# A change to a kernel

A Trainium2 kernel in Tile for eight cores. Each change is traced through the code before it is run; then its result is given, and at the end why.

## The inputs

From the reference program:

~~~python
D_MODEL = 1024
BATCH = 1
SEQ = 256
DEPTH = 2
ATTN_HEADS = 8
ATTN_HEAD_DIM = 64
ATTN_WIDTH = ATTN_HEADS * ATTN_HEAD_DIM
POOL_WINDOWS = (2, 4, 8, 16)
POOL_GROUPS = len(POOL_WINDOWS)
POOL_GROUP_DIM = 64
POOL_WIDTH = POOL_GROUPS * POOL_GROUP_DIM
SSM_GROUPS = 16
SSM_GROUP_DIM = 16
SSM_STATE = 64
SSM_WIDTH = SSM_GROUPS * SSM_GROUP_DIM
MIX_WIDTH = ATTN_WIDTH + POOL_WIDTH + SSM_WIDTH
Q_BLOCK = 128
Q_OFF = 0
K_OFF = Q_OFF + ATTN_WIDTH
V_OFF = K_OFF + ATTN_WIDTH
F_OFF = V_OFF + ATTN_WIDTH
P_OFF = F_OFF + ATTN_HEADS
S_OFF = P_OFF + POOL_WIDTH
N_IN = S_OFF + SSM_WIDTH
FFN_DIM = 2816
N_EXPERTS = 8
TOP_K = 2
EXPERT_DIM = 3584
N_DENSE = (DEPTH + 1) // 2
N_MOE = DEPTH // 2
RMS_EPS = 1e-6
DT_MIN = 1e-3
DT_MAX = 1e-1
NEG_INF = -1e30
kernel_name = "hybrid_fox_pool_s5_moe_trunk"
~~~

The reference program's inputs, by name, type and shape, before any split over the cores:

~~~text
x: bfloat16 [1, 256, 1024]
norm_mix_pre: bfloat16 [2, 1024]
norm_mix_post: bfloat16 [2, 1024]
norm_ffn_pre: bfloat16 [2, 1024]
norm_ffn_post: bfloat16 [2, 1024]
w_in: bfloat16 [2, 1024, 2056]
b_forget: bfloat16 [2, 8]
pool_w: bfloat16 [2, 4, 64, 64]
pool_scale: bfloat16 [2, 256]
ssm_a_re: bfloat16 [2, 16, 64]
ssm_a_im: bfloat16 [2, 16, 64]
ssm_b_re: bfloat16 [2, 16, 64, 16]
ssm_b_im: bfloat16 [2, 16, 64, 16]
ssm_c_re: bfloat16 [2, 16, 16, 64]
ssm_c_im: bfloat16 [2, 16, 16, 64]
ssm_d: bfloat16 [2, 16, 16]
ssm_log_dt: bfloat16 [2, 16]
ssm_w_glu: bfloat16 [2, 256, 256]
ssm_b_glu: bfloat16 [2, 256]
branch_norm_attn: bfloat16 [2, 512]
branch_norm_pool: bfloat16 [2, 256]
branch_norm_ssm: bfloat16 [2, 256]
w_out: bfloat16 [2, 1024, 1024]
ffn_w_gate: bfloat16 [1, 1024, 2816]
ffn_w_up: bfloat16 [1, 1024, 2816]
ffn_w_down: bfloat16 [1, 2816, 1024]
moe_router: bfloat16 [1, 1024, 8]
moe_w_gate: bfloat16 [1, 8, 1024, 3584]
moe_w_up: bfloat16 [1, 8, 1024, 3584]
moe_w_down: bfloat16 [1, 8, 3584, 1024]
~~~

## The kernel

This version passes the check below. Parts that the changes do not touch are left out, as marked.

~~~python
from contextlib import ExitStack
import ml_dtypes
import numpy as np
import concourse.bass as bass
from concourse import mybir
from concourse.kernels.custom_comms.mesh import tile_mesh_allgather_device, tile_mesh_alltoall_device
BF = mybir.dt.bfloat16
F16 = mybir.dt.float16
F32 = mybir.dt.float32
ACT = mybir.ActivationFunctionType
ALU = mybir.AluOpType
AX = mybir.AxisListType
GROUPS = [list(range(8))]
EIGHT = ("core_a", "core_b", "hbm")
EPS = 1e-6
MAGIC = 12582912.0
ET = mybir.EngineType
LNEXP = "natural_log_exp_and_others"
SYNC = mybir.DependencyInfo(mybir.DependencyClass.Sync, mybir.DependencyReason.DATA)
def input_shard_spec():
    return {
        "x": (None, EIGHT, None),
        "b_forget": (None, EIGHT),
        "pool_scale": (None, EIGHT),
        "ssm_a_re": (None, EIGHT, None),
        "ssm_a_im": (None, EIGHT, None),
        "ssm_b_re": (None, EIGHT, None, None),
        "ssm_b_im": (None, EIGHT, None, None),
        "ssm_c_re": (None, EIGHT, None, None),
        "ssm_c_im": (None, EIGHT, None, None),
        "ssm_d": (None, EIGHT, None),
        "ssm_log_dt": (None, EIGHT),
        "ffn_w_gate": (None, None, EIGHT),
        "ffn_w_up": (None, None, EIGHT),
        "ffn_w_down": (None, EIGHT, None),
        "moe_w_gate": (None, EIGHT, None, None),
        "moe_w_up": (None, EIGHT, None, None),
        "moe_w_down": (None, EIGHT, None, None),
    }
def _const_bf16():
    p = np.arange(128)
    ident = np.eye(128)
    tri = (p[:, None] <= p[None, :]).astype(np.float64)
    mask = np.where(p[None, :] <= p[:, None], 0.0, -1e30)
    branch = np.where(p < 64, 0, np.where(p < 96, 1, 2))
    width = np.where(p < 64, 512.0, 256.0)
    bones = (branch[:, None] == branch[None, :]) / width[None, :]
    ones = np.ones((128, 128))
    return np.concatenate([ident, tri, ones, mask, bones, ones / 1024.0], axis=1).astype(ml_dtypes.bfloat16)
def _pool_tables():
    t = np.arange(256)
    out = []
    for w in (2, 4, 8, 16):
        cnt = np.minimum(t + 1.0, w)
        a = ((t[None, :] <= t[:, None]) & (t[None, :] > t[:, None] - w)) / cnt[:, None] - np.eye(256)
        at = a.T
        out.append(np.concatenate([at[:128, :], at[128:, 128:]], axis=1))
    return np.concatenate(out, axis=0).astype(np.float16)
def _core_tables():
    out = np.zeros((8, 128, 16), np.float32)
    for e in range(8):
        out[e, :, e] = 1.0
        out[e, :, 8:8 + e] = 1.0
    return out.reshape(8 * 128, 16)
def kernel(tc, ins, outs):
    nc = tc.nc
# ... lines 67 to 70 left out
    ci_d = nc.inline_tensor(
        np.concatenate([np.eye(128), np.broadcast_to(np.arange(264), (128, 264))], axis=1).astype(np.float32), name="cf32"
    )
    pid = nc.partition_id()
    with (
        tc.sbuf_pool(name="wts", bufs=1) as wp,
        tc.sbuf_pool(name="const", bufs=1) as cp,
        tc.sbuf_pool(name="act", bufs=1) as ap,
        tc.psum_pool(name="psum", bufs=1) as pp,
        tc.manual_schedule(engines={ET.PE, ET.Activation, ET.DVE, ET.SP, ET.Pool}),
    ):
        def psA():
            return pp.tile([128, 512], F32, tag="pa", bufs=4, name="pa")
        def psD():
            return pp.tile([128, 512], F32, tag="pd", bufs=4, name="pd")
        def zero_banks(tag):
            banks = [pp.tile([128, 512], F32, tag=tag, bufs=4, name="zb") for _ in range(4)]
            for t in banks:
                nc.vector.memset(t[:], 0.0)
            return banks
        class Carve:
            def __init__(self):
                self.t, self.off = ap.tile([128, 2944], F32, tag="S", name="scr"), 0
            def __call__(self, n, dtype):
                w = n if dtype == F32 else (n + 1) // 2
                w = (w + 7) // 8 * 8
                a = self.t[:, self.off:self.off + w]
                self.off += w
                assert self.off <= 2944, self.off
                return a if dtype == F32 else a.bitcast(dtype)
        in_flight = []
        def bulk(dst, src):
            d = nc.sync.dma_start(out=dst, in_=src)
            if len(in_flight) >= 4:
                tc.add_manual_dep(d.ins, in_flight[-4].ins.name, SYNC, reason="few bulk loads in flight")
            in_flight.append(d)
        def load_win(l, start):
            w = wp.tile([128, 8, 512], BF, tag="win", name="win")
            src = ins["w_in"][l].rearrange("(k p) n -> p k n", p=128)
            start(w[:, :, 264:296], src[:, :, bass.ds(pid * 32 + 1800, 32)])
            start(w[:, :, 256:257], src[:, :, bass.ds(pid + 1536, 1)])
            for dst, off in ((128, pid * 64 + 1024), (192, (pid // 2) * 64 + 1544), (0, pid * 64), (64, pid * 64 + 512)):
                start(w[:, :, dst:dst + 64], src[:, :, bass.ds(off, 64)])
            return w
        def load_wout(l):
            w = wp.tile([128, 8, 1024], BF, tag="wout", name="wout")
            src = ins["w_out"][l]
            for lo, hi, p0, p1 in ((0, 512, 0, 64), (512, 768, 64, 96), (768, 1024, 96, 128)):
                rows = src[lo:hi, :].rearrange("(r p) n -> p r n", p=p1 - p0)
                for h in range(4):
                    bulk(w[p0:p1, 2 * h:2 * h + 2, :], rows[:, 2 * h:2 * h + 2, :])
            return w
        def load_gu(c):
            pair = []
            for key in ("moe_w_gate", "moe_w_up"):
                w = wp.tile([128, 8, 512], BF, tag=f"{key}{c}", name=f"w{c}")
                src = ins[key][0, 0].rearrange("(k p) n -> p k n", p=128)
                for h in range(4):
                    bulk(w[:, 2 * h:2 * h + 2, :], src[:, 2 * h:2 * h + 2, 512 * c:512 * (c + 1)])
                pair.append(w)
            wgu.append(pair)
        wd_src = ins["moe_w_down"][0, 0].rearrange("(k p) n -> p k n", p=128)
        def load_wd(k0, n, tag):
            w = wp.tile([128, n, 1024], BF, tag=tag, name="wd")
            for k in range(n):
                bulk(w[:, k, :], wd_src[:, k0 + k, :])
            return [w[:, k] for k in range(n)]
        C0 = Carve()
        hall0 = ap.tile([128, 8, 256], F16, tag="h4", bufs=2, name="hall")
        first = ExitStack()
        cc0 = first.enter_context(tc.collective(replica_groups=GROUPS, shared_outs=[hall0[:]], sems=1))
        xraw = C0(1024, BF)[0:32, :]
        nc.sync.dma_start(out=xraw, in_=ins["x"][0])
        cb = cp.tile([128, 768], BF, name="cb")
        nc.scalar.dma_start(out=cb[:], in_=cb_d[:, :])
        prow = cp.tile([128, 128], BF, name="prow")
        nc.vector.memset(prow[:], 0.0)
        nc.scalar.dma_start(out=prow[0:16, :], in_=ins["norm_mix_pre"].rearrange("l (k p) -> (l k) p", p=128))
        sp = cp.tile([128, 2, 4], BF, name="sp")
        for n, key in enumerate(("ssm_a_re", "ssm_a_im")):
            nc.gpsimd.dma_start(out=sp[:, :, n:n + 1], in_=ins[key].rearrange("l g (p o) -> (g p) l o", o=1))
        for g in range(2):
            nc.gpsimd.dma_start(out=sp[64 * g:64 * g + 64, :, 2:3], in_=ins["ssm_log_dt"][:, g:g + 1].partition_broadcast(64))
        nc.gpsimd.dma_start(out=sp[:, :, 3:4], in_=ins["b_forget"][:, :].partition_broadcast(128))
        win = load_win(0, lambda d, s: nc.sync.dma_start(out=d, in_=s))
        ci = cp.tile([128, 392], F32, name="ci")
        nc.scalar.dma_start(out=ci[:], in_=ci_d[:, :])
        identb, tri256, maskb = cb[:, 0:128], cb[:, 128:384], cb[:, 384:512]
        bones, ones1k = cb[:, 512:640], cb[:, 640:768]
        onesb = cb[:, 256:384]
        identf, iota, iota1 = ci[:, 0:128], ci[:, 128:384], ci[:, 129:385]
        idh = cp.tile([128, 128], F16, name="idh")
        identh = idh[:]
        tab = wp.tile([128, 4096], F32, tag="tab", name="tab")
        wglu = tab[:, 0:2048].bitcast(BF).rearrange("p (l r n) -> p l r n", l=2, r=8)
        tab_at = [2048]
        def intab(n, dtype):
            w = n if dtype == F32 else n // 2
            a = tab[:, tab_at[0]:tab_at[0] + w]
            tab_at[0] += (w + 7) // 8 * 8
            assert tab_at[0] <= 4096
            return a if dtype == F32 else a.bitcast(dtype)
        braw = intab(128, BF).rearrange("p (l n h) -> p l n h", l=2, n=2)
        craw = intab(512, BF)[0:32].rearrange("p (l n h) -> p l n h", l=2, n=2)
        nc.vector.memset(braw, 0.0)
        nc.vector.memset(craw, 0.0)
        for n, sfx in enumerate(("re", "im")):
            for g in range(2):
# ... lines 179 to 182 left out
                nc.sync.dma_start(
                    out=craw[16 * g:16 * g + 16, :, n, 64 * g:64 * g + 64],
                    in_=ins["ssm_c_" + sfx][:, g].rearrange("l h p -> h l p"),
                )
        core = cp.tile([128, 16], F32, name="core")
        nc.sync.dma_start(out=core[:], in_=ce_d[bass.ds(pid * 128, 128), :])
        sd = cp.tile([128, 4], BF, name="sd")
        nc.sync.dma_start(out=sd[0:32, 0:2].unsqueeze(2), in_=ins["ssm_d"].rearrange("l g (h o) -> (g h) l o", o=1))
        nc.sync.dma_start(out=sd[64:96, 2:4].unsqueeze(2), in_=ins["pool_scale"].rearrange("l (p o) -> p l o", o=1))
        apool = intab(384, F16)
        nc.sync.dma_start(out=apool, in_=cp_d[bass.ds((pid // 2) * 128, 128), :])
        pw = cp.tile([64, 2, 32], BF, name="pw")
        for l in range(2):
            nc.sync.dma_start(
                out=pw[:, l, :],
                in_=ins["pool_w"][l].rearrange("g c d -> (g c) d")[bass.ds((pid // 2) * 64, 64), bass.ds((pid % 2) * 32, 32)],
            )
        for n, key in ((1, "norm_mix_post"), (2, "norm_ffn_pre"), (3, "norm_ffn_post")):
            nc.sync.dma_start(out=prow[n * 16:(n + 1) * 16, :], in_=ins[key].rearrange("l (k p) -> (l k) p", p=128))
        for l in range(2):
            nc.sync.dma_start(out=wglu[96:128, l], in_=ins["ssm_w_glu"][l].rearrange("(r p) n -> p r n", p=32))
        for key, off, w in (("branch_norm_attn", 0, 64), ("branch_norm_pool", 64, 32), ("branch_norm_ssm", 96, 32)):
            nc.sync.dma_start(out=prow[64:80, off:off + w], in_=ins[key].rearrange("l (r p) -> (l r) p", p=w))
        bglu = intab(512, BF)[96:97].rearrange("p (l n) -> p l n", l=2)
        nc.sync.dma_start(out=bglu, in_=ins["ssm_b_glu"][:, :].unsqueeze(0))
        router = cp.tile([128, 8, 9], BF, name="router")
        nc.sync.dma_start(out=router[:, :, 0:8], in_=ins["moe_router"][0].rearrange("(k p) e -> p k e", p=128))
        nc.sync.dma_start(
            out=router[:, :, 8:9], in_=ins["moe_router"][0].rearrange("(k p) e -> p k e", p=128)[:, :, bass.ds(pid, 1)]
        )
        wout = load_wout(0)
        ffn = wp.tile([128, 8704], BF, tag="ffnw", name="ffn")
        ffg = ffn[:, 0:2816].rearrange("p (k n) -> p k n", k=8)
        ffu = ffn[:, 2816:5632].rearrange("p (k n) -> p k n", k=8)
        ffd = ffn[:, 5632:8704].rearrange("p (k n) -> p k n", k=3)
        for dst, key in ((ffg, "ffn_w_gate"), (ffu, "ffn_w_up")):
            src = ins[key][0].rearrange("(k p) n -> p k n", p=128)
            for h in range(4):
                bulk(dst[:, 2 * h:2 * h + 2, :], src[:, 2 * h:2 * h + 2, :])
        for k in range(2):
            bulk(ffd[:, k, :], ins["ffn_w_down"][0, 128 * k:128 * k + 128])
        bulk(ffd[0:96, 2, :], ins["ffn_w_down"][0, 256:352])
        wgu = []
        for c in range(2):
            load_gu(c)
        xT = ap.tile([128, 8, 32], F32, name="xT")
        for k in range(8):
            if k % 4 == 0:
                pt = pp.tile([128, 4, 32], BF, tag="pa", bufs=4, name="ptx")
            nc.tensor.transpose(pt[:, k % 4, :], xraw[:, 128 * k:128 * (k + 1)], identb[0:32, 0:32])
            if k % 4 == 3:
                nc.vector.tensor_copy(out=xT[:, k - 3:k + 1, :], in_=pt[:])
        epst = cp.tile([128, 1], F32, name="epst")
        nc.vector.memset(epst[:], EPS)
        par = cp.tile([128, 128], F32, name="par")
        def load_par(lo, hi):
            ptp = pp.tile([128, 128], BF, tag="pa", bufs=4, name="ptp")
            nc.tensor.transpose(ptp[:, 0:hi - lo], prow[lo:hi, :], identb[lo:hi, lo:hi])
            nc.vector.tensor_copy(out=par[:, lo:hi], in_=ptp[:, 0:hi - lo])
        def gvec(n, l):
            return par[:, n * 16 + l * 8:n * 16 + l * 8 + 8]
        nc.scalar.preload_act_table_set(LNEXP)
        load_par(0, 16)
        def over_t(v):
            return v.unsqueeze(2).to_broadcast([v.shape[0], 8, 32])
        def over_k(v):
            return v.unsqueeze(1).to_broadcast([v.shape[0], 8, 32])
        def rstd_of(src3, lhsT):
            sq = ap.tile([128, 8, 32], BF, tag="sq", bufs=2, name="sq")
            nc.scalar.activation(out=sq[:], in_=src3, func=ACT.Square)
            ss = psA()
            for k in range(8):
                nc.tensor.matmul(ss[:, 0:32], lhsT, sq[:, k, :], start=(k == 0), stop=(k == 7))
            r = ap.tile([128, 32], F32, tag="rstd", bufs=2, name="rstd")
            nc.scalar.activation(out=r[:], in_=ss[:, 0:32], func=ACT.Ln, bias=epst[:, 0:1])
            nc.scalar.activation(out=r[:], in_=r[:], func=ACT.Exp, scale=-0.5)
            return r
        def scaled(src3, g, r, dtype, name):
            t = ap.tile([128, 8, 32], F32, tag="xg", bufs=1, name="xg")
            nc.vector.tensor_tensor(out=t[:], in0=src3, in1=over_t(g), op=ALU.mult)
            o = ap.tile([128, 8, 32], dtype, tag=name, bufs=1, name=name)
            nc.vector.tensor_tensor(out=o[:], in0=t[:], in1=over_k(r[:]), op=ALU.mult)
            return o
        def prenorm_gather(n, l):
            r = rstd_of(xT[:], ones1k)
            h = scaled(xT[:], gvec(n, l), r, F16, "hown")
            hall = ap.tile([128, 8, 256], F16, tag="h4", bufs=2, name="hall")
            tile_mesh_allgather_device(
                tc, hall[:].rearrange("p k (r t) -> p k r t", r=8), h[:], "R p k t -> S p k R t", replica_groups=GROUPS
            )
            return hall[:]
        def postnorm_add(f3, n, l, dst=None):
            r = rstd_of(f3, ones1k)
            t = scaled(f3, gvec(n, l), r, F32, "mf")
            nc.vector.tensor_tensor(out=xT[:] if dst is None else dst, in0=xT[:], in1=t[:], op=ALU.add)
# ... lines 278 to 283 left out
        hT = hall0[:]
        TT = nc.vector.tensor_tensor
        spf = cp.tile([128, 2, 4], F32, name="spf")
        nc.vector.tensor_copy(out=spf[:], in_=sp[:])
        cs = intab(1024, F16).rearrange("p (l n t) -> p l n t", l=2, n=2)
        sv = cp.tile([128, 2, 16], F32, name="sv")
        def col(i, n=1):
            return sv[:, :, i:i + n]
        def ts(out, in0, a, b, op0, op1, eng=nc.vector):
            eng.tensor_scalar(out=out, in0=in0, scalar1=a, scalar2=b, op0=op0, op1=op1)
        are, aim = spf[:, :, 0:1], spf[:, :, 1:2]
        nc.scalar.activation(out=col(0), in_=spf[:, :, 2:3], func=ACT.Exp)
        TT(out=col(1), in0=are, in1=col(0), op=ALU.mult)
        TT(out=col(2), in0=aim, in1=col(0), op=ALU.mult)
# ... lines 298 to 300 left out
        TT(out=col(2), in0=col(2), in1=col(4), op=ALU.subtract)
        ts(col(11), col(2), 0.25, 0.0, ALU.add, ALU.add)
        ts(col(12), col(11), MAGIC, MAGIC, ALU.add, ALU.subtract)
        TT(out=col(11), in0=col(11), in1=col(12), op=ALU.subtract)
# ... lines 305 to 307 left out
        def turns(l, eng):
            for n, shift in ((0, 0.25), (1, 0.0)):
                ts(ph[l][:, n, :], iota, sv[:, l, 2:3], shift, ALU.mult, ALU.add, eng)
            ts(rn[l], ph[l], MAGIC, MAGIC, ALU.add, ALU.subtract, eng)
            eng.tensor_tensor(out=ph[l], in0=ph[l], in1=rn[l], op=ALU.subtract)
# ... lines 313 to 335 left out
        def scaled_c(l):
            ptc = pp.tile([128, 2, 32], BF, tag="pd", bufs=4, name="ptc")
            for n in range(2):
                nc.tensor.transpose(ptc[:, n, :], craw[:, l, n, :], identb[0:32, 0:32])
            cr, cim = sv[:, l, 8:9], sv[:, l, 9:10]
            tmp = ctmp[:, l]
            for n in range(2):
                ts(tmp[:, n, :], ptc[:, 1 - n, :], cim, 0.0, ALU.mult, ALU.add)
            nc.vector.scalar_tensor_tensor(out=cT[:, l, 0, :], in0=ptc[:, 0, :], scalar=cr, in1=tmp[:, 0, :], op0=ALU.mult, op1=ALU.subtract)
            nc.vector.scalar_tensor_tensor(out=cT[:, l, 1, :], in0=ptc[:, 1, :], scalar=cr, in1=tmp[:, 1, :], op0=ALU.mult, op1=ALU.add)
            ts(cT[:, l, 2, :], cT[:, l, 1, :], -1.0, 0.0, ALU.mult, ALU.add)
            ts(cT[:, l, 1, :], cT[:, l, 0, :], -1.0, 0.0, ALU.mult, ALU.add)
# ... lines 348 to 350 left out
        dd = cp.tile([32, 2, 32], BF, name="dd")
        sdf = cp.tile([128, 4], F32, name="sdf")
        for l in range(2):
            ptb = pp.tile([32, 2, 128], BF, tag="pa", bufs=4, name="ptb")
# ... lines 355 to 358 left out
        def params_rest():
            nc.vector.tensor_copy(out=sdf[0:32, 0:2], in_=sd[0:32, 0:2])
            nc.vector.tensor_copy(out=sdf[64:96, 2:4], in_=sd[64:96, 2:4])
            for l in range(2):
                ts(dd[:, l, :], identb[0:32, 0:32], sdf[0:32, l:l + 1], 0.0, ALU.mult, ALU.add)
        def mixer(l, hT, win, wout):
            def tok(k, b):
                return hT[:, k, 128 * b:128 * (b + 1)]
            C = Carve()
            mine = ap.tile([128, 256], F16, tag="mine", name="mine")
# ... lines 369 to 386 left out
            z = ap.tile([128, 2], F32, tag="z", name="z")
            za = ap.tile([128, 2], F32, tag="za", name="za")
# ... lines 389 to 399 left out
            zs = ap.tile([128, 2, 2], F32, tag="zs", name="zs")
            zh = ap.tile([128, 2], F16, tag="zh", name="zh")
# ... lines 402 to 430 left out
            def two(n):
                return cs[:, l, n, :].unsqueeze(1).to_broadcast([128, 2, 256])
            pr = C(384, F16)
            st = ap.tile([128, 6], F32, tag="st", name="st")
            dg = C(256, F16).rearrange("p (b n) -> p b n", b=2)
            spans = ((0, 128), (128, 256))
            def rowmax(b):
                lo, n = spans[b]
                nc.vector.tensor_reduce(out=st[:, b:b + 1], in_=p_s[b][:, 0:n], axis=AX.X, op=ALU.max, negate=True)
            def soft(b):
                lo, n = spans[b]
                nc.scalar.activation(
                    out=pr[:, lo:lo + n], in_=p_s[b][:, 0:n], func=ACT.Exp, bias=st[:, b:b + 1], accum_out=st[:, 2 + b:3 + b]
                )
            def diag(b):
                nc.vector.reciprocal(out=st[:, 4 + b:5 + b], in_=st[:, 2 + b:3 + b])
                ts(dg[:, b, :], identb, st[:, 4 + b:5 + b], 0.0, ALU.mult, ALU.add)
# ... lines 448 to 493 left out
            mix = ap.tile([128, 8, 32], F16, tag="mix", name="mix")
# ... lines 495 to 508 left out
            mf = ap.tile([128, 8, 32], F32, tag="mf", name="mf")
            nc.vector.tensor_copy(out=mf[0:96], in_=mix[0:96])
            gz = ap.tile([128, 8, 32], F32, tag="gz", name="gz")[96:128]
# ... lines 512 to 523 left out
        def exchange_sum(part):
            rec = ap.tile([128, 8, 256], F16, tag="h4", bufs=2, name="rec")
# ... lines 526 to 545 left out
        hT = prenorm_gather(2, 0)
        nc.scalar.preload_act_table_set("silu_and_others")
        hid = Carve()(768, F16).rearrange("p (m t) -> p m t", m=3)
        for m, w in enumerate((128, 128, 96)):
            p_a, p_b = psA(), psA()
            for k in range(8):
                nc.tensor.matmul(p_a[0:w, 0:256], ffg[:, k, 128 * m:128 * m + w], hT[:, k, :], start=(k == 0), stop=(k == 7))
            for k in range(8):
                nc.tensor.matmul(p_b[0:w, 0:256], ffu[:, k, 128 * m:128 * m + w], hT[:, k, :], start=(k == 0), stop=(k == 7))
            sg = ap.tile([128, 256], F32, tag="sg", bufs=2, name="sg")
            nc.scalar.activation(out=sg[0:w], in_=p_a[0:w, 0:256], func=ACT.Silu)
            nc.vector.tensor_tensor(out=hid[0:w, m, :], in0=sg[0:w], in1=p_b[0:w, 0:256], op=ALU.mult)
        nc.scalar.preload_act_table_set(LNEXP)
        part = ap.tile([128, 8, 8, 32], F16, tag="h4", bufs=2, name="part")
        for m in range(8):
            p_c = psD()
            for k, w in enumerate((128, 128, 96)):
                nc.tensor.matmul(p_c[:, 0:256], ffd[0:w, k, 128 * m:128 * (m + 1)], hid[0:w, k, :], start=(k == 0), stop=(k == 2))
            src = p_c[:, 0:256].rearrange("p (s t) -> p s t", s=8)
            if m % 2 == 0:
                nc.scalar.activation(out=part[:, :, m, :], in_=src, func=ACT.Copy)
            else:
                nc.vector.tensor_copy(out=part[:, :, m, :], in_=src)
        wd = load_wd(0, 8, "ffnw")
        postnorm_add(exchange_sum(part), 3, 0)
        hT = prenorm_gather(0, 1)
        mixer(1, hT, win1, wout1)
        wd += load_wd(8, 8, "wout")
        wd += load_wd(16, 8, "tab")
        wd += load_wd(24, 4, "win")
        hT = prenorm_gather(2, 1)
        gu = zero_banks("pa")
        htok = ap.tile([128, 2, 1024], F16, tag="h4", bufs=2, name="htok")
        p_l = psD()
        for b in range(2):
            for k in range(8):
                nc.tensor.matmul(p_l[:, 9 * b:9 * b + 9], hT[:, k, 128 * b:128 * (b + 1)], router[:, k, :], start=(k == 0), stop=(k == 7))
        lg = ap.tile([128, 2, 9], F32, tag="lg", name="lg")
        nc.vector.tensor_copy(out=lg[:], in_=p_l[:, 0:18].rearrange("p (b e) -> p b e", b=2))
        for b in range(2):
            for h in range(2):
                p_h = pp.tile([128, 4, 128], F16, tag="pd", bufs=4, name="p_h")
                for k in range(4):
                    nc.tensor.transpose(p_h[:, k, :], hT[:, 4 * h + k, 128 * b:128 * (b + 1)], identh)
                nc.scalar.activation(
                    out=htok[:, b, 512 * h:512 * (h + 1)].rearrange("p (k n) -> p k n", k=4), in_=p_h[:], func=ACT.Copy
                )
        top = ap.tile([128, 2, 8], F32, tag="top", name="top")
        tmp = ap.tile([128, 2, 8], F32, tag="tmp", name="tmp")
        ge = ap.tile([128, 2, 8], F32, tag="ge", name="ge")
        rt = ap.tile([128, 2, 6], F32, tag="rt", name="rt")
        def s(i):
            return rt[:, :, i:i + 1]
        l8 = lg[:, :, 0:8]
        le = lg[:, :, 8:9]
        le8 = le.to_broadcast([128, 2, 8])
        TT(out=tmp[:], in0=l8, in1=le8, op=ALU.is_equal)
        TT(out=ge[:], in0=l8, in1=le8, op=ALU.is_gt)
        TT(out=tmp[:], in0=tmp[:], in1=core[:, 8:16].unsqueeze(1).to_broadcast([128, 2, 8]), op=ALU.mult)
        nc.vector.max(out=top[:, 0, :], in_=lg[:, 0, 0:8])
        TT(out=tmp[:], in0=tmp[:], in1=ge[:], op=ALU.add)
        nc.vector.max(out=top[:, 1, :], in_=lg[:, 1, 0:8])
        nc.vector.tensor_reduce(out=rt[:, :, 1], in_=tmp[:], axis=AX.X, op=ALU.add)
        TT(out=s(2), in0=le, in1=top[:, :, 0:1], op=ALU.subtract)
        selh = ap.tile([128, 2], F16, tag="selh", name="selh")
        ts(selh[:], rt[:, :, 1], 1.5, 0.0, ALU.is_lt, ALU.add)
        TT(out=s(3), in0=top[:, :, 1:2], in1=top[:, :, 0:1], op=ALU.subtract)
        p_p = psD()
        for b in range(2):
            nc.tensor.matmul(p_p[:, 2:3], onesb, selh[:, b:b + 1], start=(b == 0), stop=(b == 1))
        for b in range(2):
            nc.tensor.matmul(p_p[:, b:b + 1], tri256[:, 0:128], selh[:, b:b + 1], start=True, stop=(b == 0))
            if b == 1:
                nc.tensor.matmul(p_p[:, 1:2], onesb, selh[:, 0:1], start=False, stop=True)
        nc.scalar.activation(out=rt[:, :, 2:4], in_=rt[:, :, 2:4], func=ACT.Exp)
        off = ap.tile([128, 2], F32, tag="off", name="off")
        ts(off[:], selh[:], -1000.0, 1000.0, ALU.mult, ALU.add)
        pos = ap.tile([128, 2], F32, tag="pos", name="pos")
        cnt = ap.tile([128, 1], mybir.dt.int32, tag="cnt", name="cnt")
        TT(out=pos[:], in0=p_p[:, 0:2], in1=off[:], op=ALU.add)
        sel = ap.tile([128, 2, 256], F16, tag="sel", name="sel")
        ts(cnt[:], p_p[:, 2:3], 1.0, 0.0, ALU.max, ALU.add)
        for b in range(2):
            ts(sel[:, b, :], iota1, pos[:, b:b + 1], 0.0, ALU.is_equal, ALU.add)
        n_sel = nc.values_load(cnt[0:1, 0:1], engines=[ET.PE], min_val=1, max_val=256)
        nreg = nc.tensor.shape_register(0)
        nc.tensor.move_shape([nreg], [[(1, n_sel)]])
        nc.scalar.preload_act_table_set("silu_and_others")
        def mm_n(o, lhsT, rhs, start, stop):
            nc.tensor.matmul(o.shape_from_register(nreg), lhsT, rhs.shape_from_register(nreg), start=start, stop=stop)
        S = Carve()
        hs = S(2048, BF).rearrange("p (k c) -> p k c", k=8)
        hid0 = S(1024, BF).rearrange("p (m c) -> p m c", m=4)
        y = S(2048, F16).rearrange("p (m c) -> p m c", m=8)
        sgT = S(512, F16).rearrange("p (j t) -> p j t", j=2)
        for q in range(4):
            p_h = psD()
            for k in range(2):
                for b in range(2):
                    nc.tensor.matmul(
                        p_h[:, 256 * k:256 * (k + 1)],
                        htok[:, b, 128 * (2 * q + k):128 * (2 * q + k + 1)],
                        sel[:, b, :],
                        start=(b == 0),
                        stop=(b == 1),
                    )
            (nc.vector.tensor_copy if q % 2 else nc.scalar.copy)(
                out=hs[:, 2 * q:2 * q + 2, :], in_=p_h[:].rearrange("p (k c) -> p k c", k=2)
            )
        def gate_up(m, hid):
            cw, mo = wgu[m // 4], 128 * (m % 4)
            p_a = gu[m % 4]
            for g in range(2):
                for k in range(8):
                    mm_n(p_a[:, 256 * g:256 * (g + 1)], cw[g][:, k, mo:mo + 128], hs[:, k, :], k == 0, k == 7)
            sg = ap.tile([128, 256], F32, tag="sg", bufs=2, name="sg")
            nc.scalar.activation(out=sg[:], in_=p_a[:, 0:256], func=ACT.Silu)
            TT(out=hid, in0=sg[:], in1=p_a[:, 256:512], op=ALU.mult)
        hid = []
        for m in range(4):
            hid.append(hid0[:, m, :])
            gate_up(m, hid[m])
        ts(s(3), s(3), 1.0, 0.0, ALU.add, ALU.add)
        nc.vector.reciprocal(out=s(3), in_=s(3))
        TT(out=s(2), in0=s(2), in1=s(3), op=ALU.mult)
        selg = ap.tile([128, 2, 256], F16, tag="selg", name="selg")
        for b in range(2):
            ts(selg[:, b, :], sel[:, b, :], rt[:, b, 2:3], 0.0, ALU.mult, ALU.add)
        p_g = pp.tile([128, 2, 256], F16, tag="pd", bufs=4, name="p_g")
        hid1 = wp.tile([128, 16, 256], BF, tag="moe_w_gate0", name="hid1")
        hid2 = wp.tile([128, 8, 256], BF, tag="moe_w_up0", name="hid2")
        for m in range(4, 28):
            hid.append(hid1[:, m - 4, :] if m < 20 else hid2[:, m - 20, :])
            gate_up(m, hid[m])
            if m == 5:
                for j in range(2):
                    for b in range(2):
                        nc.tensor.transpose(p_g[:, j, 128 * b:128 * (b + 1)], selg[:, b, 128 * j:128 * (j + 1)], identh)
                nc.vector.tensor_copy(out=sgT, in_=p_g[:])
                dn = zero_banks("pd")
        yT = wp.tile([128, 2, 1024], F16, tag="moe_w_gate1", name="yT")
        part = ap.tile([128, 8, 8, 32], F16, tag="h4", bufs=2, name="part")
        def turn(m0):
            pt = pp.tile([128, 2, 256], F16, tag="pa", bufs=4, name="pt")
            for j in range(2):
                for m in range(2):
                    nc.tensor.transpose(pt[:, j, 128 * m:128 * (m + 1)], y[:, m0 + m, 128 * j:128 * (j + 1)], identh)
            nc.vector.tensor_copy(out=yT[:, :, 128 * m0:128 * m0 + 256], in_=pt[:])
        def scatter(m0):
            p_c = psA()
            for m in range(2):
                for j in range(2):
                    nc.tensor.matmul(
                        p_c[:, 256 * m:256 * (m + 1)], yT[:, j, 128 * (m0 + m):128 * (m0 + m + 1)], sgT[:, j, :], start=(j == 0), stop=(j == 1)
                    )
            nc.scalar.activation(
                out=part[:, :, m0:m0 + 2, :].rearrange("p s m t -> p m s t"),
                in_=p_c[:].rearrange("p (m s t) -> p m s t", m=2, s=8),
                func=ACT.Copy,
            )
        for m in range(8):
            o = dn[m // 2][:, 256 * (m % 2):256 * (m % 2) + 256]
            for k in range(28):
                mm_n(o, wd[k][:, 128 * m:128 * (m + 1)], hid[k], k == 0, k == 27)
            (nc.vector.tensor_copy if m % 2 else nc.scalar.copy)(out=y[:, m, :], in_=o)
            if m % 2 == 0 and m > 0:
                turn(m - 2)
            elif m > 1:
                scatter(m - 3)
        turn(6)
        scatter(6)
        nc.scalar.preload_act_table_set(LNEXP)
        xo = ap.tile([128, 8, 32], BF, tag="xo", name="xo")
        postnorm_add(exchange_sum(part), 3, 1, xo[:])
        ob = Carve()(1024, BF)[0:32, :]
        for h in range(2):
            p_o = pp.tile([128, 512], BF, tag="pa", bufs=4, name="p_o")
            for k in range(4):
                nc.tensor.transpose(p_o[0:32, 128 * k:128 * (k + 1)], xo[:, 4 * h + k, :], identb)
            (nc.scalar.copy if h else nc.vector.tensor_copy)(out=ob[:, 512 * h:512 * (h + 1)], in_=p_o[0:32, :])
        oall = wp.tile([32, 8, 1024], BF, tag="wout", name="oall")
        tile_mesh_allgather_device(tc, oall[:], ob, "R p f -> S p R f", replica_groups=GROUPS)
        nc.sync.dma_start(out=out[0].rearrange("(r p) f -> p r f", p=32), in_=oall[:])
~~~

## The check

Each version is built for the chip and then run in the instruction-level simulator with its race detector on. The run must end, and the outputs must be finite and agree with the reference within bounds. A version can fail by a data race, a semaphore race, a deadlock, NaN or inf, wrong values, a read of memory that it has not written, or a refusal by the build. The simulator fills memory that was never written with NaN and refuses most reads of bytes that still belong to an earlier tile. Tile gives a tile its slot at its first write; tiles of one tag take their slots in the order in which the code first writes them, while other ready work may be reordered; a deadlock over slots is found when the kernel is built.

## Change 1, to the kernel above

~~~diff
--- before.py
+++ after.py
@@ -12,6 +12,7 @@
 AX = mybir.AxisListType
 GROUPS = [list(range(8))]
 EIGHT = ("core_a", "core_b", "hbm")
+PAIRS = ("core_a", "core_b")
 EPS = 1e-6
 MAGIC = 12582912.0
 ET = mybir.EngineType
@@ -33,9 +34,9 @@
         "ffn_w_gate": (None, None, EIGHT),
         "ffn_w_up": (None, None, EIGHT),
         "ffn_w_down": (None, EIGHT, None),
-        "moe_w_gate": (None, EIGHT, None, None),
-        "moe_w_up": (None, EIGHT, None, None),
-        "moe_w_down": (None, EIGHT, None, None),
+        "moe_w_gate": (None, PAIRS, None, "hbm"),
+        "moe_w_up": (None, PAIRS, None, "hbm"),
+        "moe_w_down": (None, PAIRS, "hbm", None),
     }
 def _const_bf16():
     p = np.arange(128)
@@ -58,9 +59,10 @@
     return np.concatenate(out, axis=0).astype(np.float16)
 def _core_tables():
     out = np.zeros((8, 128, 16), np.float32)
-    for e in range(8):
-        out[e, :, e] = 1.0
-        out[e, :, 8:8 + e] = 1.0
+    for r in range(8):
+        e = r // 2 * 2
+        out[r, :, 0:e] = 1.0
+        out[r, :, 8:8 + e + 1] = 1.0
     return out.reshape(8 * 128, 16)
 def kernel(tc, ins, outs):
     nc = tc.nc
@@ -83,11 +85,8 @@
             return pp.tile([128, 512], F32, tag="pa", bufs=4, name="pa")
         def psD():
             return pp.tile([128, 512], F32, tag="pd", bufs=4, name="pd")
-        def zero_banks(tag):
-            banks = [pp.tile([128, 512], F32, tag=tag, bufs=4, name="zb") for _ in range(4)]
-            for t in banks:
-                nc.vector.memset(t[:], 0.0)
-            return banks
+        def four_banks(tag):
+            return [pp.tile([128, 512], F32, tag=tag, bufs=4, name="zb") for _ in range(4)]
         class Carve:
             def __init__(self):
                 self.t, self.off = ap.tile([128, 2944], F32, tag="S", name="scr"), 0
@@ -124,12 +123,17 @@
             pair = []
             for key in ("moe_w_gate", "moe_w_up"):
                 w = wp.tile([128, 8, 512], BF, tag=f"{key}{c}", name=f"w{c}")
-                src = ins[key][0, 0].rearrange("(k p) n -> p k n", p=128)
-                for h in range(4):
-                    bulk(w[:, 2 * h:2 * h + 2, :], src[:, 2 * h:2 * h + 2, 512 * c:512 * (c + 1)])
+                for e in range(2):
+                    lo, hi = max(512 * c, 1792 * e), min(512 * (c + 1), 1792 * (e + 1))
+                    if lo >= hi:
+                        continue
+                    src = ins[key][0, e].rearrange("(k p) n -> p k n", p=128)[:, :, lo - 1792 * e:hi - 1792 * e]
+                    step = 2 if hi - lo == 512 else 4
+                    for k in range(0, 8, step):
+                        bulk(w[:, k:k + step, lo - 512 * c:hi - 512 * c], src[:, k:k + step, :])
                 pair.append(w)
             wgu.append(pair)
-        wd_src = ins["moe_w_down"][0, 0].rearrange("(k p) n -> p k n", p=128)
+        wd_src = ins["moe_w_down"][0].rearrange("e (k p) n -> p (e k) n", p=128)
         def load_wd(k0, n, tag):
             w = wp.tile([128, n, 1024], BF, tag=tag, name="wd")
             for k in range(n):
@@ -152,6 +156,8 @@
         for g in range(2):
             nc.gpsimd.dma_start(out=sp[64 * g:64 * g + 64, :, 2:3], in_=ins["ssm_log_dt"][:, g:g + 1].partition_broadcast(64))
         nc.gpsimd.dma_start(out=sp[:, :, 3:4], in_=ins["b_forget"][:, :].partition_broadcast(128))
+        for t in four_banks("pa") + four_banks("pd"):
+            nc.vector.memset(t[:], 0.0)
         win = load_win(0, lambda d, s: nc.sync.dma_start(out=d, in_=s))
         ci = cp.tile([128, 392], F32, name="ci")
         nc.scalar.dma_start(out=ci[:], in_=ci_d[:, :])
@@ -205,10 +211,10 @@
             nc.sync.dma_start(out=prow[64:80, off:off + w], in_=ins[key].rearrange("l (r p) -> (l r) p", p=w))
         bglu = intab(512, BF)[96:97].rearrange("p (l n) -> p l n", l=2)
         nc.sync.dma_start(out=bglu, in_=ins["ssm_b_glu"][:, :].unsqueeze(0))
-        router = cp.tile([128, 8, 9], BF, name="router")
+        router = cp.tile([128, 8, 10], BF, name="router")
         nc.sync.dma_start(out=router[:, :, 0:8], in_=ins["moe_router"][0].rearrange("(k p) e -> p k e", p=128))
         nc.sync.dma_start(
-            out=router[:, :, 8:9], in_=ins["moe_router"][0].rearrange("(k p) e -> p k e", p=128)[:, :, bass.ds(pid, 1)]
+            out=router[:, :, 8:10], in_=ins["moe_router"][0].rearrange("(k p) e -> p k e", p=128)[:, :, bass.ds(pid // 2 * 2, 2)]
         )
         wout = load_wout(0)
         ffn = wp.tile([128, 8704], BF, tag="ffnw", name="ffn")
@@ -574,14 +580,14 @@
         wd += load_wd(16, 8, "tab")
         wd += load_wd(24, 4, "win")
         hT = prenorm_gather(2, 1)
-        gu = zero_banks("pa")
-        htok = ap.tile([128, 2, 1024], F16, tag="h4", bufs=2, name="htok")
+        gu = four_banks("pa")
+        htok = ap.tile([128, 2, 1024], BF, tag="h4", bufs=2, name="htok")
         p_l = psD()
         for b in range(2):
             for k in range(8):
-                nc.tensor.matmul(p_l[:, 9 * b:9 * b + 9], hT[:, k, 128 * b:128 * (b + 1)], router[:, k, :], start=(k == 0), stop=(k == 7))
-        lg = ap.tile([128, 2, 9], F32, tag="lg", name="lg")
-        nc.vector.tensor_copy(out=lg[:], in_=p_l[:, 0:18].rearrange("p (b e) -> p b e", b=2))
+                nc.tensor.matmul(p_l[:, 10 * b:10 * b + 10], hT[:, k, 128 * b:128 * (b + 1)], router[:, k, :], start=(k == 0), stop=(k == 7))
+        lg = ap.tile([128, 2, 10], F32, tag="lg", name="lg")
+        nc.vector.tensor_copy(out=lg[:], in_=p_l[:, 0:20].rearrange("p (b e) -> p b e", b=2))
         for b in range(2):
             for h in range(2):
                 p_h = pp.tile([128, 4, 128], F16, tag="pd", bufs=4, name="p_h")
@@ -591,128 +597,151 @@
                     out=htok[:, b, 512 * h:512 * (h + 1)].rearrange("p (k n) -> p k n", k=4), in_=p_h[:], func=ACT.Copy
                 )
         top = ap.tile([128, 2, 8], F32, tag="top", name="top")
-        tmp = ap.tile([128, 2, 8], F32, tag="tmp", name="tmp")
-        ge = ap.tile([128, 2, 8], F32, tag="ge", name="ge")
-        rt = ap.tile([128, 2, 6], F32, tag="rt", name="rt")
-        def s(i):
-            return rt[:, :, i:i + 1]
-        l8 = lg[:, :, 0:8]
-        le = lg[:, :, 8:9]
-        le8 = le.to_broadcast([128, 2, 8])
+        tmp = ap.tile([128, 2, 2, 8], F32, tag="tmp", name="tmp")
+        ge = ap.tile([128, 2, 2, 8], F32, tag="ge", name="ge")
+        rank = ap.tile([128, 4], F32, tag="rank", name="rank")
+        gate = ap.tile([128, 2, 3], F32, tag="gate", name="gate")
+        gateh = ap.tile([128, 2, 2], F16, tag="gateh", name="gateh")
+        l8 = lg[:, :, 0:8].unsqueeze(2).to_broadcast([128, 2, 2, 8])
+        le8 = lg[:, :, 8:10].unsqueeze(3).to_broadcast([128, 2, 2, 8])
+        lower = core[:, 0:16].rearrange("p (e j) -> p e j", e=2).unsqueeze(1).to_broadcast([128, 2, 2, 8])
         TT(out=tmp[:], in0=l8, in1=le8, op=ALU.is_equal)
         TT(out=ge[:], in0=l8, in1=le8, op=ALU.is_gt)
-        TT(out=tmp[:], in0=tmp[:], in1=core[:, 8:16].unsqueeze(1).to_broadcast([128, 2, 8]), op=ALU.mult)
+        TT(out=tmp[:], in0=tmp[:], in1=lower, op=ALU.mult)
         nc.vector.max(out=top[:, 0, :], in_=lg[:, 0, 0:8])
         TT(out=tmp[:], in0=tmp[:], in1=ge[:], op=ALU.add)
         nc.vector.max(out=top[:, 1, :], in_=lg[:, 1, 0:8])
-        nc.vector.tensor_reduce(out=rt[:, :, 1], in_=tmp[:], axis=AX.X, op=ALU.add)
-        TT(out=s(2), in0=le, in1=top[:, :, 0:1], op=ALU.subtract)
-        selh = ap.tile([128, 2], F16, tag="selh", name="selh")
-        ts(selh[:], rt[:, :, 1], 1.5, 0.0, ALU.is_lt, ALU.add)
-        TT(out=s(3), in0=top[:, :, 1:2], in1=top[:, :, 0:1], op=ALU.subtract)
+        nc.vector.tensor_reduce(out=rank[:], in_=tmp[:].rearrange("p b e j -> p (b e) j"), axis=AX.X, op=ALU.add)
+        TT(out=gate[:, :, 0:2], in0=lg[:, :, 8:10], in1=top[:, :, 0:1].to_broadcast([128, 2, 2]), op=ALU.subtract)
+        selh = ap.tile([128, 4], F16, tag="selh", name="selh")
+        ts(selh[:], rank[:], 1.5, 0.0, ALU.is_lt, ALU.add)
+        TT(out=gate[:, :, 2:3], in0=top[:, :, 1:2], in1=top[:, :, 0:1], op=ALU.subtract)
         p_p = psD()
         for b in range(2):
-            nc.tensor.matmul(p_p[:, 2:3], onesb, selh[:, b:b + 1], start=(b == 0), stop=(b == 1))
-        for b in range(2):
-            nc.tensor.matmul(p_p[:, b:b + 1], tri256[:, 0:128], selh[:, b:b + 1], start=True, stop=(b == 0))
-            if b == 1:
-                nc.tensor.matmul(p_p[:, 1:2], onesb, selh[:, 0:1], start=False, stop=True)
-        nc.scalar.activation(out=rt[:, :, 2:4], in_=rt[:, :, 2:4], func=ACT.Exp)
-        off = ap.tile([128, 2], F32, tag="off", name="off")
+            nc.tensor.matmul(p_p[:, 4:6], onesb, selh[:, 2 * b:2 * b + 2], start=(b == 0), stop=(b == 1))
+        nc.tensor.matmul(p_p[:, 0:4], tri256[:, 0:128], selh[:], start=True, stop=False)
+        nc.tensor.matmul(p_p[:, 2:4], onesb, selh[:, 0:2], start=False, stop=True)
+        nc.scalar.activation(out=gate[:], in_=gate[:], func=ACT.Exp)
+        off = ap.tile([128, 4], F32, tag="off", name="off")
         ts(off[:], selh[:], -1000.0, 1000.0, ALU.mult, ALU.add)
-        pos = ap.tile([128, 2], F32, tag="pos", name="pos")
-        cnt = ap.tile([128, 1], mybir.dt.int32, tag="cnt", name="cnt")
-        TT(out=pos[:], in0=p_p[:, 0:2], in1=off[:], op=ALU.add)
-        sel = ap.tile([128, 2, 256], F16, tag="sel", name="sel")
-        ts(cnt[:], p_p[:, 2:3], 1.0, 0.0, ALU.max, ALU.add)
-        for b in range(2):
-            ts(sel[:, b, :], iota1, pos[:, b:b + 1], 0.0, ALU.is_equal, ALU.add)
-        n_sel = nc.values_load(cnt[0:1, 0:1], engines=[ET.PE], min_val=1, max_val=256)
-        nreg = nc.tensor.shape_register(0)
-        nc.tensor.move_shape([nreg], [[(1, n_sel)]])
+        pos = ap.tile([128, 4], F32, tag="pos", name="pos")
+        cnt = ap.tile([128, 2], mybir.dt.int32, tag="cnt", name="cnt")
+        TT(out=pos[:], in0=p_p[:, 0:4], in1=off[:], op=ALU.add)
+        ts(cnt[:], p_p[:, 4:6], 1.0, 0.0, ALU.max, ALU.add)
+        sel = ap.tile([128, 2, 2, 256], BF, tag="sel", name="sel")
+        def select(e):
+            for b in range(2):
+                ts(sel[:, e, b, :], iota1, pos[:, 2 * b + e:2 * b + e + 1], 0.0, ALU.is_equal, ALU.add)
+        select(0)
+        regs = []
+        for e in range(2):
+            n_sel = nc.values_load(cnt[0:1, e:e + 1], engines=[ET.PE], min_val=1, max_val=256)
+            regs.append(nc.tensor.shape_register(e))
+            nc.tensor.move_shape([regs[e]], [[(1, n_sel)]])
         nc.scalar.preload_act_table_set("silu_and_others")
-        def mm_n(o, lhsT, rhs, start, stop):
-            nc.tensor.matmul(o.shape_from_register(nreg), lhsT, rhs.shape_from_register(nreg), start=start, stop=stop)
+        def mm_n(e, o, lhsT, rhs, start, stop):
+            nc.tensor.matmul(o.shape_from_register(regs[e]), lhsT, rhs.shape_from_register(regs[e]), start=start, stop=stop)
         S = Carve()
-        hs = S(2048, BF).rearrange("p (k c) -> p k c", k=8)
+        hs = [S(2048, BF).rearrange("p (k c) -> p k c", k=8) for _ in range(2)]
+        y = [t.bitcast(F16) for t in hs]
         hid0 = S(1024, BF).rearrange("p (m c) -> p m c", m=4)
-        y = S(2048, F16).rearrange("p (m c) -> p m c", m=8)
-        sgT = S(512, F16).rearrange("p (j t) -> p j t", j=2)
-        for q in range(4):
-            p_h = psD()
-            for k in range(2):
-                for b in range(2):
-                    nc.tensor.matmul(
-                        p_h[:, 256 * k:256 * (k + 1)],
-                        htok[:, b, 128 * (2 * q + k):128 * (2 * q + k + 1)],
-                        sel[:, b, :],
-                        start=(b == 0),
-                        stop=(b == 1),
-                    )
-            (nc.vector.tensor_copy if q % 2 else nc.scalar.copy)(
-                out=hs[:, 2 * q:2 * q + 2, :], in_=p_h[:].rearrange("p (k c) -> p k c", k=2)
-            )
-        def gate_up(m, hid):
+        def gather(e, banks):
+            for q in range(4):
+                for k in range(2):
+                    for b in range(2):
+                        mm_n(
+                            e,
+                            banks[q][:, 256 * k:256 * (k + 1)],
+                            htok[:, b, 128 * (2 * q + k):128 * (2 * q + k + 1)],
+                            sel[:, e, b, :],
+                            b == 0,
+                            b == 1,
+                        )
+                (nc.vector.tensor_copy if q % 2 else nc.scalar.copy)(
+                    out=hs[e][:, 2 * q:2 * q + 2, :], in_=banks[q][:].rearrange("p (k c) -> p k c", k=2)
+                )
+        hid = []
+        def gate_up(m):
+            e = m // 14
             cw, mo = wgu[m // 4], 128 * (m % 4)
             p_a = gu[m % 4]
             for g in range(2):
                 for k in range(8):
-                    mm_n(p_a[:, 256 * g:256 * (g + 1)], cw[g][:, k, mo:mo + 128], hs[:, k, :], k == 0, k == 7)
+                    mm_n(e, p_a[:, 256 * g:256 * (g + 1)], cw[g][:, k, mo:mo + 128], hs[e][:, k, :], k == 0, k == 7)
             sg = ap.tile([128, 256], F32, tag="sg", bufs=2, name="sg")
             nc.scalar.activation(out=sg[:], in_=p_a[:, 0:256], func=ACT.Silu)
-            TT(out=hid, in0=sg[:], in1=p_a[:, 256:512], op=ALU.mult)
-        hid = []
+            TT(out=hid[m], in0=sg[:], in1=p_a[:, 256:512], op=ALU.mult)
+        dn = four_banks("pd")
+        gather(0, dn)
         for m in range(4):
             hid.append(hid0[:, m, :])
-            gate_up(m, hid[m])
-        ts(s(3), s(3), 1.0, 0.0, ALU.add, ALU.add)
-        nc.vector.reciprocal(out=s(3), in_=s(3))
-        TT(out=s(2), in0=s(2), in1=s(3), op=ALU.mult)
-        selg = ap.tile([128, 2, 256], F16, tag="selg", name="selg")
-        for b in range(2):
-            ts(selg[:, b, :], sel[:, b, :], rt[:, b, 2:3], 0.0, ALU.mult, ALU.add)
-        p_g = pp.tile([128, 2, 256], F16, tag="pd", bufs=4, name="p_g")
+            gate_up(m)
+        select(1)
         hid1 = wp.tile([128, 16, 256], BF, tag="moe_w_gate0", name="hid1")
         hid2 = wp.tile([128, 8, 256], BF, tag="moe_w_up0", name="hid2")
+        selT = ap.tile([128, 2, 2, 256], BF, tag="selT", name="selT")
+        gcol = ap.tile([128, 4], F32, tag="gcol", name="gcol")
+        def combine(e, bank):
+            pt = bank[:, 0:256].bitcast(BF).rearrange("p (j t) -> p j t", j=2)
+            for j in range(2):
+                for b in range(2):
+                    nc.tensor.transpose(pt[:, j, 128 * b:128 * (b + 1)], sel[:, e, b, 128 * j:128 * (j + 1)], identb)
+            nc.vector.tensor_copy(out=selT[:, e], in_=pt)
+            for j in range(2):
+                for b in range(2):
+                    nc.tensor.matmul(
+                        bank[:, 256 + j:257 + j], sel[:, e, b, 128 * j:128 * (j + 1)], gateh[:, b, e:e + 1], start=(b == 0), stop=(b == 1)
+                    )
+            nc.vector.tensor_copy(out=gcol[:, 2 * e:2 * e + 2], in_=bank[:, 256:258])
         for m in range(4, 28):
             hid.append(hid1[:, m - 4, :] if m < 20 else hid2[:, m - 20, :])
-            gate_up(m, hid[m])
+            gate_up(m)
+            if m == 8:
+                gather(1, dn)
             if m == 5:
-                for j in range(2):
-                    for b in range(2):
-                        nc.tensor.transpose(p_g[:, j, 128 * b:128 * (b + 1)], selg[:, b, 128 * j:128 * (j + 1)], identh)
-                nc.vector.tensor_copy(out=sgT, in_=p_g[:])
-                dn = zero_banks("pd")
-        yT = wp.tile([128, 2, 1024], F16, tag="moe_w_gate1", name="yT")
+                ts(gate[:, :, 2:3], gate[:, :, 2:3], 1.0, 0.0, ALU.add, ALU.add)
+                nc.vector.reciprocal(out=gate[:, :, 2:3], in_=gate[:, :, 2:3])
+                TT(out=gateh[:], in0=gate[:, :, 0:2], in1=gate[:, :, 2:3].to_broadcast([128, 2, 2]), op=ALU.mult)
+            if m == 16:
+                combine(0, dn[0])
+                combine(1, dn[1])
+        yT = wp.tile([128, 2, 2, 1024], F16, tag="moe_w_gate1", name="yT")
         part = ap.tile([128, 8, 8, 32], F16, tag="h4", bufs=2, name="part")
-        def turn(m0):
+        def turn(e, m0):
             pt = pp.tile([128, 2, 256], F16, tag="pa", bufs=4, name="pt")
             for j in range(2):
                 for m in range(2):
-                    nc.tensor.transpose(pt[:, j, 128 * m:128 * (m + 1)], y[:, m0 + m, 128 * j:128 * (j + 1)], identh)
-            nc.vector.tensor_copy(out=yT[:, :, 128 * m0:128 * m0 + 256], in_=pt[:])
+                    nc.tensor.transpose(pt[:, j, 128 * m:128 * (m + 1)], y[e][:, m0 + m, 128 * j:128 * (j + 1)], identh)
+            for j in range(2):
+                ts(yT[:, e, j, 128 * m0:128 * m0 + 256], pt[:, j, :], gcol[:, 2 * e + j:2 * e + j + 1], 0.0, ALU.mult, ALU.add)
         def scatter(m0):
             p_c = psA()
             for m in range(2):
-                for j in range(2):
-                    nc.tensor.matmul(
-                        p_c[:, 256 * m:256 * (m + 1)], yT[:, j, 128 * (m0 + m):128 * (m0 + m + 1)], sgT[:, j, :], start=(j == 0), stop=(j == 1)
-                    )
+                for e in range(2):
+                    for j in range(2):
+                        nc.tensor.matmul(
+                            p_c[:, 256 * m:256 * (m + 1)],
+                            yT[:, e, j, 128 * (m0 + m):128 * (m0 + m + 1)],
+                            selT[:, e, j, :],
+                            start=(e == 0 and j == 0),
+                            stop=(e == 1 and j == 1),
+                        )
             nc.scalar.activation(
                 out=part[:, :, m0:m0 + 2, :].rearrange("p s m t -> p m s t"),
                 in_=p_c[:].rearrange("p (m s t) -> p m s t", m=2, s=8),
                 func=ACT.Copy,
             )
-        for m in range(8):
-            o = dn[m // 2][:, 256 * (m % 2):256 * (m % 2) + 256]
-            for k in range(28):
-                mm_n(o, wd[k][:, 128 * m:128 * (m + 1)], hid[k], k == 0, k == 27)
-            (nc.vector.tensor_copy if m % 2 else nc.scalar.copy)(out=y[:, m, :], in_=o)
-            if m % 2 == 0 and m > 0:
-                turn(m - 2)
-            elif m > 1:
-                scatter(m - 3)
-        turn(6)
+        for e in range(2):
+            for m in range(8):
+                o = dn[m // 2][:, 256 * (m % 2):256 * (m % 2) + 256]
+                for k in range(14):
+                    mm_n(e, o, wd[14 * e + k][:, 128 * m:128 * (m + 1)], hid[14 * e + k], k == 0, k == 13)
+                (nc.vector.tensor_copy if m % 2 else nc.scalar.copy)(out=y[e][:, m, :], in_=o)
+                if m % 2 == 0 and m > 0:
+                    turn(e, m - 2)
+                elif e == 1 and m > 1:
+                    scatter(m - 3)
+            turn(e, 6)
         scatter(6)
         nc.scalar.preload_act_table_set(LNEXP)
         xo = ap.tile([128, 8, 32], BF, tag="xo", name="xo")
~~~

### Trace

Step 1. The hunks in order.
- `PAIRS` and the specs for `moe_w_gate`, `moe_w_up`, `moe_w_down`: two experts per core, half of the 3584 hidden columns each.
- `_core_tables`: columns 0:8 and 8:16 become "lower expert" masks for two experts.
- `zero_banks` becomes `four_banks`, with no memset.
- `load_gu`: the loads split at column 1792; `wd_src` becomes `p (e k) n`, over both experts.
- Eight memsets near the kernel's start, over all `pa` and `pd` slots.
- `router` grows from 9 to 10 columns.
- `gu` takes `four_banks("pa")`; `htok` becomes BF16; `lg` has 10 columns.
- Routing tiles `rank`, `gate`, `gateh`, `pos`, `cnt`, `sel` for two experts, and two shape registers.
- `hs` twice, `y` a bitcast of `hs`; `gather` through `dn` with register shapes.
- `combine`, `selT`, `gcol`, `yT`, `turn`, `scatter`, and the down loop per expert.

Step 2. Do shards and indices agree? With `EIGHT` ordered core_a, core_b, hbm, rank r has pair r//2 and half r%2. `pid // 2 * 2` gives its first expert, and the router slice of 2 gives both. For r=5, e=4: mask 0 covers j<4, mask 1 covers j<5 (`8:8 + e + 1`). These match `lower`. The printed code reads `core` nowhere else; left-out lines are not guessed at.

Step 3. Do the loads fill every tile? c=0: lo=0, hi=512, four pieces of 2 k. c=3: expert 0 gives 1536..1792 into columns 0:256, expert 1 gives 1792..2048 into 256:512, each in two pieces of 4 k. c=6: 3072..3584 from expert 1, source 1280..1792. That is four pieces per key throughout. In `p (e k) n`, the step of k is 128 rows with 14 of them, and 14*128=1792 is the step of e, so the merge is regular. Row block 14 is expert 1's first, matching `wd[14 * e + k]`.

Step 4. Does the carve fit? Two `hs` take 1024 words each, `hid0` 512: 2560 of 2944. `y[0]` overwrites `hs[0]`, whose last reader is `gate_up(13)`; the first write to `y[0]` comes after down matmuls that need `hid[13]`, so it is later by data. `hid1` is 8192 bytes and `yT` is 2*2*1024*2=8192 bytes, equal to the gate tiles they follow. Outside the carve, `sel` gains 1024 bytes and `selT` adds 2048; the SBUF total cannot be formed from the printed lines.

Step 5. Is the routing PSUM sound? `p_p[:, 4:6]` is a closed group before `p_p[:, 0:4]` starts. The Trainium skill's PSUM page says that a first matmul clears the bank's bits and not its data, so columns 4:6 keep their counts. Then `p_p[:, 2:4]` with `start=False` adds onto bits just set. Columns 2:4 are block 1 for both experts, and `selh[:, 0:2]` is block 0: correct prefix sums.

Step 6. Who writes what the gather copies read? `dn = four_banks("pd")` creates four new tiles. Their slots held `p_l`, four `p_h` and `p_p`, all `pd` tiles. The first writes of `dn[0]` are
`banks[q][:, 256 * k:256 * (k + 1)]` through `o.shape_from_register(regs[e])`, that is n_sel columns from 0 and n_sel columns from 256. `cnt` is the number of tokens that chose expert e; 256 tokens with two choices among eight experts average 64. With n=64, columns 0:64 and 256:320 are written.

The reader is `in_=banks[q][:].rearrange("p (k c) -> p k c", k=2)`, all 512 columns. Columns 64:256 and 320:512 of `dn[0]` have no writer under that name.

Step 7. Do the new memsets cover them? `for t in four_banks("pa") + four_banks("pd")` writes eight other tiles near the kernel's start. Those tiles were released and their slots reused many times: `ptc`, `p_c`, `p_l`, `p_h`, `p_p`. The memset leaves finite contents in PSUM, but it is not a write to `dn`. The removed `nc.vector.memset(t[:], 0.0)` was applied to the very tiles used as `gu` and `dn`, which gave each full width before a partial write. So at q=0 the ScalarE copy reads bytes that still belong to an earlier `pd` tile, and the simulator refuses such a read.

Step 8. Does any core avoid it? Only if n_sel is 256 for expert 0 on that core. Eight counts sum to 512, so at most two experts could reach 256, and other cores meet the short case. The finding does not depend on the schedule.

Step 9. The same for `gu`. `gate_up(0)` writes n columns of each half, then `in_=p_a[:, 0:256]` and `in1=p_a[:, 256:512]` read full halves. Columns past n are unwritten in that tile, so it is the same fault, met after the gather.

Step 10. If such reads were let through, are the values harmless? Stale columns enter `hs`, but `rhs.shape_from_register` reads only n columns of it. In `y` they reach `turn`, where `gcol` is 0 for unselected rows and `selT` rows are 0. A finite F16 value gives 0; a stale word above the F16 range would give inf times 0. The contents there are old F16 or BF16 pairs, or small FP32 values, so this is unlikely but not closed.

Step 11. Remaining places. `combine` at m=16 uses `dn[0]` and `dn[1]` after `gather(1)` at m=8; its transposes write all 256 columns of its BF16 view and columns 256:258 are written before the copy. `gateh` is written at m=5, before `combine`. `select(1)` precedes `gather(1)`. `turn` takes `pa` slots after `gate_up(27)`, the last user of `gu`. `part` takes the `h4` slot of `hall`, last read by the router matmuls and transposes. No slot cycle shows.

Step 12. Weighing. The full-width read of `dn[0]` after writes of n_sel columns comes first and occurs on every schedule; `gu` follows with the same fault. The forecast is a refused read of bytes that still belong to an earlier PSUM tile. The remaining doubt is whether the early memset counts as covering the reused slots; by tile ownership it does not.

Verdict before the run: it reads memory that it has not written, or goes out of bounds (chance of passing: 23 in 100).

### Result

The version read memory that it had not written, or went out of bounds.

~~~text
concourse.bass_interp.WorkerFailure: Worker process crashed during simulation: 1 (exit code 1), 2 (exit code 1), 3 (exit code 1), 4 (exit code 1), 5 (exit code 1), 6 (exit code 1), 7 (exit code 1), 8 (exit code 1)
Worker 1 raised RuntimeError: Attempt to read data for psum tensor zb_1393 (id: 79) accessed memory that's potentially conflicting with
- zb_136 (line 89, id: 5)
- p_h_1315 (line 593, id: 75)
~~~

## Trying a fix

Steps 6 and 7 found this: zb_1393 is a tile of `dn`, written only n_sel columns wide and copied full width. The rest still belongs to p_h_1315 and the early memset's zb_136. Step 9's `gu` needs the same full-width write, so `four_banks` must supply it.

~~~diff
--- before.py
+++ after.py
@@ -87,5 +87,8 @@
             return pp.tile([128, 512], F32, tag="pd", bufs=4, name="pd")
         def four_banks(tag):
-            return [pp.tile([128, 512], F32, tag=tag, bufs=4, name="zb") for _ in range(4)]
+            banks = [pp.tile([128, 512], F32, tag=tag, bufs=4, name="zb") for _ in range(4)]
+            for t in banks:
+                nc.vector.memset(t[:], 0.0)
+            return banks
         class Carve:
             def __init__(self):
@@ -157,6 +160,4 @@
             nc.gpsimd.dma_start(out=sp[64 * g:64 * g + 64, :, 2:3], in_=ins["ssm_log_dt"][:, g:g + 1].partition_broadcast(64))
         nc.gpsimd.dma_start(out=sp[:, :, 3:4], in_=ins["b_forget"][:, :].partition_broadcast(128))
-        for t in four_banks("pa") + four_banks("pd"):
-            nc.vector.memset(t[:], 0.0)
         win = load_win(0, lambda d, s: nc.sync.dma_start(out=d, in_=s))
         ci = cp.tile([128, 392], F32, name="ci")
~~~

Each `gu` and `dn` tile is now written over all 512 columns before any short matmul, so every full-width copy reads its own tile. The memsets wait only for earlier readers of `p_h` and `p_p`, so no slot cycle appears. No space is added. The risk left is a second fault behind the gather, in `combine` with its BF16 view of a bank, or in the scatter; the trace and a recount find none. Chance of passing: 86 in 100.

The patched version passed the check.

With the `gu` and `dn` tiles zeroed, no short-write fault is reported. That bears out the cause for `dn`; for `gu` the fault follows from the code alone. It passed only in the simulator, not on a chip. The patch cures the fault, but gives up the change's early memsets and puts VectorE writes ahead of `gather(0, dn)`. "The memsets wait only for earlier readers of `p_h` and `p_p`" is false: those of `gu` wait for earlier `pa` tiles. No run tested dropping the early loop alone.

## Why change 1 failed

The rule comes from the message's "potentially conflicting with": a tile owns only what is written under its own name. In the kernel before the change, `zero_banks` cleared the very tiles used, and the gather used plain matmuls over all 256 columns of a half.

On a chip the padding would hold stale bits. Register shapes and zero `gcol` and `selT` discard finite ones, so mostly the checker objects. A stale word that overflows F16 in `y` would give inf times 0 (not run).

The trace in hindsight. Steps 6 and 7 decided it, and the message bears out both: earlier owners remained, and the early memset tile was one of them.

Step 11 has one false count: "all 256 columns of its BF16 view". The view is 2*256 = 512 BF16 columns, filling 256 FP32 words; its conclusion stands. The other numbers recount: 2560 of 2944, 8192 bytes, average 64.

Step 9's second fault, in `gu`, was never reported by a run; the patched version zeroes `gu` as well. The result closes step 12's doubt about the early memset; step 10's inf question about the failing version stays open (not run). Step 4's SBUF total was left open; the version did reach simulation.

To carry over. When a memset is moved from the tiles actually used to earlier tiles of the same tag, compare the columns each new tile is written with the columns its readers take, especially where a register sets the written width.
